# A change to a kernel

A Trainium2 kernel in raw Bass for eight cores. Each change is traced through the code before it is run; then its result is given, and at the end why.

## The inputs

From the reference program:

~~~python
D_MODEL = 1024
BATCH = 2
SEQ = 8192
DEPTH = 1
PLE_DIM = 256
D_MIX = D_MODEL
RET_HEADS = 4
RET_HEAD_DIM = 128
RET_WIDTH = RET_HEADS * RET_HEAD_DIM
RET_CHUNK = 128
MLA_HEADS = 8
MLA_NOPE_DIM = 64
MLA_ROPE_DIM = 32
MLA_QK_DIM = MLA_NOPE_DIM + MLA_ROPE_DIM
MLA_V_DIM = 64
MLA_Q_LORA = 384
MLA_KV_LORA = 256
Q_BLOCK = 128
IN_COLS = 4 * RET_WIDTH + MLA_Q_LORA + MLA_KV_LORA + MLA_ROPE_DIM
D_FF = ((8 * D_MODEL // 3 + 255) // 256) * 256
ROPE_BASE = 10000.0
EPS = 1e-6
def setup_inputs(seed: int = 0) -> dict:
    key = jax.random.key(seed)
    ks = jax.random.split(key, 24)
    L = DEPTH
    def nrm(k, shape, fan_in):
        return jax.random.normal(k, shape, jnp.float32) * (fan_in ** -0.5)
    def gain(k, shape):
        return 1.0 + 0.05 * jax.random.normal(k, shape, jnp.float32)
    return {
        "x": jax.random.normal(ks[0], (BATCH, SEQ, D_MODEL), jnp.float32),
        "p": jax.random.normal(ks[1], (DEPTH, BATCH, SEQ, PLE_DIM), jnp.float32),
        "positions": jnp.broadcast_to(jnp.arange(SEQ, dtype=jnp.int32)[None], (BATCH, SEQ)),
        "pre_mix_norm": gain(ks[2], (L, D_MODEL)),
        "w_in": nrm(ks[3], (L, D_MODEL, IN_COLS), D_MODEL),
        "ret_gn_w": gain(ks[4], (L, RET_WIDTH)),
        "mla_q_norm": gain(ks[5], (L, MLA_Q_LORA)),
        "w_uq": nrm(ks[6], (L, MLA_Q_LORA, MLA_HEADS * MLA_QK_DIM), MLA_Q_LORA),
        "mla_kv_norm": gain(ks[7], (L, MLA_KV_LORA)),
        "w_ukv": nrm(ks[8], (L, MLA_KV_LORA, MLA_HEADS * (MLA_NOPE_DIM + MLA_V_DIM)), MLA_KV_LORA),
        "w_o": nrm(ks[9], (L, D_MIX, D_MODEL), D_MIX),
        "post_mix_norm": gain(ks[10], (L, D_MODEL)),
        "pre_ffn_norm": gain(ks[11], (L, D_MODEL)),
        "w_gate": nrm(ks[12], (L, D_MODEL, D_FF), D_MODEL),
        "w_up": nrm(ks[13], (L, D_MODEL, D_FF), D_MODEL),
        "w_down": nrm(ks[14], (L, D_FF, D_MODEL), D_FF),
        "post_ffn_norm": gain(ks[15], (L, D_MODEL)),
        "w_ple_proj": nrm(ks[16], (L, PLE_DIM, D_MODEL), PLE_DIM),
        "ple_norm": gain(ks[17], (L, D_MODEL)),
        "w_ple_gate": nrm(ks[18], (L, D_MODEL, D_MODEL), D_MODEL),
        "b_ple_gate": 0.02 * jax.random.normal(ks[19], (L, D_MODEL), jnp.float32),
    }
~~~

## The kernel

This version passes the check below. Parts that the changes do not touch are left out, as marked.

~~~python
import contextlib
import math
import numpy as np
import concourse.bass as bass
import concourse.mybir as mybir
from concourse.bass_utils import run_bass_kernel_spmd
F32 = mybir.dt.float32
BF16 = mybir.dt.bfloat16
I32 = mybir.dt.int32
AF = mybir.ActivationFunctionType
ALU = mybir.AluOpType
D = 1024
S = 8192
NBLK = 64
NG = 8
NCH = 16
NOWN = 16
INC = 2720
# ... lines 19 to 25 left out
class Arena:
# ... lines 27 to 29 left out
        self.top = 0
    def f32(self, cols):
        off = self.top
        self.top += cols
        assert self.top <= self.n, ("arena overflow", self.top, self.n)
        return self.t[:, off:off + cols]
    def bf(self, cols):
        return self.f32((cols + 1) // 2).bitcast(BF16)[:, 0:cols]
# ... lines 38 to 40 left out
    def __init__(self, e, sem, start=0):
        self.e = e
        self.sem = sem
# ... lines 44 to 49 left out
def build_program():
    nc = bass.Bass("TRN2", target_bir_lowering=False)
    def din(name, shape, dt=F32):
        return nc.dram_tensor(name, shape, dt, kind="ExternalInput").ap()
    x_all = din("x_all", [S, D])
    x_turned = din("x_turned", [NCH, 128, 8, 512])
    p_own = din("p_own", [NOWN * 128, 256])
    pos_all = din("pos_all", [128, NBLK], I32)
    chunk_end = din("chunk_end", [128, 8])
# ... lines 59 to 65 stand in the diff
    w_uq = din("w_uq", [384, 768])
    mla_kv_norm = din("mla_kv_norm", [256])
    w_ukv = din("w_ukv", [256, 1024])
    w_o = din("w_o", [D, D])
    post_mix_norm = din("post_mix_norm", [D])
    pre_ffn_norm = din("pre_ffn_norm", [D])
    w_gate = din("w_gate", [D, DFF])
    w_up = din("w_up", [D, DFF])
    w_down = din("w_down", [DFF, D])
# ... lines 75 to 84 left out
    def sem(name):
        return es.enter_context(nc.semaphore(name))
    A = Arena(es.enter_context(nc.sbuf_tensor("arena", [128, ACOLS], F32))[:, :], ACOLS)
    PS = es.enter_context(nc.psum_tensor("ps", [128, 4096], F32))[:, :]
    banks = [PS[:, i * 512:(i + 1) * 512] for i in range(8)]
    pairs = [PS[:, i * 1024:(i + 1) * 1024] for i in range(4)]
# ... lines 91 to 93 left out
    ident = A.bf(128)
# ... lines 95 to 110 left out
    cqnT = A.bf(3 * 2048)
    KT_A = A.bf(S)
    retT = A.bf(4 * 2048)
    m_ph12 = A.top
    m_attw = m_ph12 + 8192
    ck3 = ckvnT.rearrange("p (k t) -> p k t", k=2)
    cq3 = cqnT.rearrange("p (k t) -> p k t", k=3)
    rt3 = retT.rearrange("p (k t) -> p k t", k=4)
    w_in_sb = A.bf(8 * INC)
    w_in3 = w_in_sb.rearrange("p (k n) -> p k n", k=8)
    pmn = A.f32(8)
    XT = [A.bf(4096).rearrange("p (k t) -> p k t", k=8) for _ in range(2)]
    XS = [A.f32(1024) for _ in range(2)]
# ... lines 124 to 160 left out
    geps = [A.f32(4) for _ in range(2)]
# ... lines 162 to 164 left out
    Rsel = A.bf(512)
    ckvn = [A.bf(1024) for _ in range(2)]
    krs = [A.f32(128) for _ in range(2)]
    kr1 = A.f32(128)
    kr2 = A.f32(128)
# ... lines 170 to 176 stand in the diff
    che3 = che.rearrange("p (a s) -> p a s", a=2)
# ... lines 178 to 184 stand in the diff
    g_trig, a_trig, a_sx, v_st, a_sd, v_xr = sem("g_trig"), sem("a_trig"), sem("a_sx"), sem("v_st"), sem("a_sd"), sem("v_xr")
    p_rk, p_rv, p_ck, p_rq, p_rg, p_cq = sem("p_rk"), sem("p_rv"), sem("p_ck"), sem("p_rq"), sem("p_rg"), sem("p_cq")
    v_rk, v_ve, a_vm, v_ck, v_rq, v_cqn, v_pt = (sem("v_rk"), sem("v_ve"), sem("a_vm"), sem("v_ck"), sem("v_rq"),
                                                 sem("v_cqn"), sem("v_pt"))
    a_rc, a_rcq, a_sg, a_tc, a_tk, a_qk, a_gn, a_cq, a_ro = (sem("a_rc"), sem("a_rcq"), sem("a_sg"), sem("a_tc"), sem("a_tk"),
                                                             sem("a_qk"), sem("a_gn"), sem("a_cq"), sem("a_ro"))
    g_kb, g_qb, g_kr, g_T, g_ro, v_R = sem("g_kb"), sem("g_qb"), sem("g_kr"), sem("g_T"), sem("g_ro"), sem("v_R")
# ... lines 192 to 225 stand in the diff
        e.wait_ge(g_const, 1)
        def proj(n, c0, ncols, bank):
            xt = XT[(n // 4) % 2]
            t = slice((n % 4) * 128, (n % 4 + 1) * 128)
            for kc in range(8):
                ins = e.matmul(bank[:, 0:ncols], lhsT=xt[:, kc, t], rhs=w_in3[:, kc, c0:c0 + ncols], start=(kc == 0), stop=(kc == 7))
            return ins
        def project(n):
            c, s = n // 4, n % 4
            if s == 0:
                e.wait_ge(d_xT[c % 2], 16 * (c // 2 + 1))
            if s == 0:
                k0 = 0
                if c >= 1:
                    e.wait_ge(v_pt, c)
            elif s == 1:
                k0 = 6
                e.wait_ge(v_ck, 4 * c + 1)
            elif s == 2:
                k0 = 9
                e.wait_ge(v_cqn, c + 1)
            else:
                k0 = 13
                e.wait_ge(v_rk, 4 * c + 3)
            proj(n, 512, 512, banks[k0 % 4]).then_inc(p_rk, 1)
            if s == 0:
                if c >= 1:
                    e.wait_ge(v_rk, 4 * c)
            elif s == 1:
                e.wait_ge(v_rq, c + 1)
            elif s == 2:
                e.wait_ge(v_rk, 4 * c + 2)
            else:
                e.wait_ge(v_ve, 4 * c + 3)
            proj(n, 1024, 512, banks[(k0 + 1) % 4]).then_inc(p_rv, 1)
            if s == 0:
                if c >= 1:
                    e.wait_ge(v_ve, 4 * c)
            elif s == 1:
                e.wait_ge(a_sg, c + 1)
            elif s == 2:
                e.wait_ge(v_ve, 4 * c + 2)
            else:
                e.wait_ge(v_ck, 4 * c + 3)
            proj(n, 2432, 288, banks[(k0 + 2) % 4]).then_inc(p_ck, 1)
            if s == 0:
                if c >= 1:
                    e.wait_ge(v_ck, 4 * c)
                proj(n, 0, 512, banks[3]).then_inc(p_rq, 1)
                e.wait_ge(v_rk, 4 * c + 1)
                proj(n, 1536, 512, banks[0]).then_inc(p_rg, 1)
                e.wait_ge(v_ve, 4 * c + 1)
                proj(n, 2048, 384, banks[1]).then_inc(p_cq, 1)
        def update(n):
            c, s = n // 4, n % 4
            e.wait_ge(g_kb, n + 1)
            e.wait_ge(v_ve, n + 1)
# ... lines 283 to 287 left out
            if s >= 1:
                e.wait_ge(a_vm, 3 * c + s)
# ... lines 290 to 334 left out
        def turn_cq(c):
# ... lines 336 to 338 left out
            for k in range(3):
                ins = e.transpose(out=t6[:, k * 128:(k + 1) * 128], in_=cqn[:, k * 128:(k + 1) * 128], identity=ident)
            ins.then_inc(p_tcq, 1)
        def turn_out(c):
            t6 = banks[6].bitcast(BF16)
            e.wait_ge(a_cq, min(c + 2, NCH))
            e.wait_ge(g_ro, c + 1)
# ... lines 346 to 356 stand in the diff
                turn_latent(c - 1)
            if s == 1:
                if c >= 1:
# ... lines 360 to 369 left out
        e.wait_ge(g_pad, 1)
        e.wait_ge(a_pad, 4)
        for ib in range(NOWN):
            ins = e.transpose(out=banks[ib // 4][:, (ib % 4) * 128:(ib % 4 + 1) * 128], in_=pad[:, ib, :], identity=identf)
            if ib % 4 == 3:
                ins.then_inc(p_pad, 1)
        e.wait_ge(a_tc, NCH)
        turn_out(NCH - 1)
    def act_stage1(e):
        ca.e = e
        e.wait_ge(d_misc, 64)
# ... lines 381 to 385 left out
        def squares(n):
            e.wait_ge(d_x[n % 2], 16 * (n // 2 + 1))
            e.activation(out=XS[n % 2], in_=XS[n % 2], func=AF.Square, accum_out=xss[:, n:n + 1]).then_inc(a_sx, 1)
        def tables(c):
            t = CS[c % 2]
            e.wait_ge(g_trig, c + 1)
            if c >= 2:
                e.wait_ge(v_rk, 4 * c - 4)
                e.wait_ge(v_rq, c - 1)
                e.wait_ge(g_kr, c - 1)
            e.activation(out=t[:, 0:320], in_=TD, func=AF.Sin, scale=-2 * PI)
            e.activation(out=t[:, 320:640], in_=TC_, func=AF.Sin, scale=-2 * PI).then_inc(a_trig, 1)
# ... lines 398 to 412 stand in the diff
            ca.settle()
            bank = banks[(2, 8, 11, 15)[s] % 4]
            ca.mark(e.activation(out=junk[:, 0:256], in_=bank[:, 0:256], func=AF.Square, accum_out=css[:, n:n + 1]))
            ca.settle()
            e.activation(out=csd[:, n:n + 1], in_=css[:, n:n + 1], func=AF.Sqrt, bias=xep[:, n:n + 1], scale=1.0 / 256).then_inc(a_rc, 1)
            if s >= 1:
                e.wait_ge(v_ve, n + 1)
                if s == 3:
                    e.wait_ge(p_u, n - 1)
                e.activation(out=VM[s % 2], in_=VE[s], func=AF.Copy, scale=bef[:, (c % 2) * 4 + s:(c % 2) * 4 + s + 1]).then_inc(a_vm, 1)
# ... lines 423 to 425 left out
            if s == 0:
                e.wait_ge(p_cq, c + 1)
                ca.mark(e.activation(out=junk[:, 0:384], in_=banks[1][:, 0:384], func=AF.Square, accum_out=qst[:, 3 * c:3 * c + 1]))
                ca.settle()
                e.activation(out=qst[:, 3 * c + 1:3 * c + 2], in_=qst[:, 3 * c:3 * c + 1], func=AF.Sqrt, bias=xep[:, n:n + 1], scale=1.0 / 384).then_inc(a_rcq, 1)
# ... lines 431 to 433 left out
                e.activation(out=SGT[c % 2], in_=banks[0], func=AF.Silu, scale=xr[:, n:n + 1]).then_inc(a_sg, 1)
                if c + 1 < NCH:
                    tables(c + 1)
                if c >= 1:
                    e.wait_ge(p_tc, c)
                    e.copy(out=ck3[:, :, (c - 1) * 512:c * 512], in_=banks[6].bitcast(BF16).rearrange("p (k t) -> p k t", k=2)).then_inc(a_tc, 1)
                    e.wait_ge(p_tk, c)
                    e.copy(out=KT_A[64:128, (c - 1) * 512:c * 512], in_=banks[7].bitcast(BF16)[64:128, 0:512]).then_inc(a_tk, 1)
# ... lines 442 to 446 left out
            if s == 2:
                e.wait_ge(p_tcq, c + 1)
                e.copy(out=cq3[:, :, c * 128:(c + 1) * 128], in_=banks[6].bitcast(BF16)[:, 0:384].rearrange("p (k t) -> p k t", k=3)).then_inc(a_cq, 1)
# ... lines 450 to 456 left out
        e.copy(out=ck3[:, :, (c - 1) * 512:c * 512], in_=banks[6].bitcast(BF16).rearrange("p (k t) -> p k t", k=2)).then_inc(a_tc, 1)
        e.wait_ge(p_tk, c)
        e.copy(out=KT_A[64:128, (c - 1) * 512:c * 512], in_=banks[7].bitcast(BF16)[64:128, 0:512]).then_inc(a_tk, 1)
        e.wait_ge(p_ck, NB)
        e.wait_ge(p_cq, NCH)
        e.wait_ge(g_kr, NCH)
        for lo, src, f in ((64, Cq3, SM_SCALE), (80, Cq3, SM_SCALE), (96, Sq3, -SM_SCALE), (112, Sq3, SM_SCALE)):
            e.activation(out=pad[:, :, lo:lo + 16], in_=src, func=AF.Copy, scale=f).then_inc(a_pad, 1)
# ... lines 465 to 468 left out
    def dve_stage1(e):
        cv.e = e
        e.wait_ge(d_pos, 16)
        e.wait_ge(d_misc, 64)
        e.tensor_copy(out=pos_f, in_=pos_i).then_inc(v_pos, 1)
        e.tensor_scalar(out=inv80, in0=inv80, scalar1=1.0 / (2 * PI), scalar2=None, op0=ALU.mult).then_inc(v_pos, 1)
        e.wait_ge(a_const, 1)
        e.tensor_scalar(out=dk, in0=dk, scalar1=128.0 ** -0.5, scalar2=None, op0=ALU.mult)
        e.tensor_scalar(out=gg, in0=gg, scalar1=EPS, scalar2=None, op0=ALU.mult).then_inc(v_const, 1)
        def row_stats(c):
            q = slice(4 * c, 4 * c + 4)
            a = c % 2
            e.wait_ge(a_sx, 4 * c + 4)
            e.wait_ge(v_const, 1)
            if c >= 2:
                e.wait_ge(v_ve, 4 * c - 4)
# ... lines 485 to 491 left out
            e.tensor_tensor(out=dkr[a].rearrange("p (s h) -> p s h", s=4), in0=dk4[:, a, :, :], in1=xr2[:, q].unsqueeze(2).to_broadcast([128, 4, 4]),
                            op=ALU.mult).then_inc(v_st, 1)
        def row_scale(c):
            q = slice(4 * c, 4 * c + 4)
            e.wait_ge(a_sd, c + 1)
# ... lines 497 to 518 left out
        def group_norm(c):
# ... lines 520 to 524 left out
            for h in range(4):
                ins = e.tensor_scalar(out=yn[:, h * 128:(h + 1) * 128], in0=banks[7][:, h * 128:(h + 1) * 128],
                                      scalar1=gnst[:, 24 + 2 * h:25 + 2 * h], scalar2=gnst[:, 40 + h:41 + h], op0=ALU.subtract, op1=ALU.mult)
            ins.then_inc(v_yn, 1)
        def carry_on(c):
            e.wait_ge(p_u, 4 * c + 4)
            e.wait_ge(g_T, c + 1)
            if c >= 1:
                e.wait_ge(p_y, c)
# ... lines 534 to 541 stand in the diff
            c, s = n // 4, n % 4
            t = CS[c % 2]
            rk, rv, ck = [banks[((0, 6, 9, 13)[s] + i) % 4] for i in range(3)]
            e.wait_ge(a_trig, c + 1)
            e.wait_ge(p_rk, n + 1)
            if n >= 2:
                e.wait_ge(g_kb, n - 1)
            rope_products(rk, t, s, KT1[n % 2], KT2[n % 2]).then_inc(v_rk, 1)
            e.wait_ge(p_rv, n + 1)
# ... lines 551 to 555 left out
            e.tensor_tensor(out=ve_of(n).rearrange("p (h d) -> p h d", h=4), in0=rv.rearrange("p (h d) -> p h d", h=4),
                            in1=dkr[c % 2][:, s * 4:s * 4 + 4].unsqueeze(2).to_broadcast([128, 4, 128]), op=ALU.mult).then_inc(v_ve, 1)
# ... lines 558 to 567 left out
            e.tensor_scalar(out=krs[c % 2][:, s * 32:(s + 1) * 32], in0=ck[:, 256:288], scalar1=xr[:, n:n + 1], scalar2=None, op0=ALU.mult).then_inc(v_ck, 1)
            if s == 0:
                e.wait_ge(p_rq, c + 1)
                if c >= 1:
                    e.wait_ge(g_qb, c)
                e.wait_ge(g_trig, min(c + 2, NCH))
                rope_products(banks[3], t, 0, QT1, QT2).then_inc(v_rq, 1)
# ... lines 575 to 579 left out
                e.tensor_scalar(out=cqn, in0=banks[1][:, 0:384], scalar1=qst[:, 3 * c + 2:3 * c + 3], scalar2=None, op0=ALU.mult).then_inc(v_cqn, 1)
                if c >= 1:
                    carry_on(c - 1)
            if s == 2:
# ... lines 584 to 590 left out
                e.tensor_tensor(out=PT.rearrange("p (h c) -> p h c", h=4), in0=banks[0].rearrange("p (h c) -> p h c", h=4),
                                in1=cmask.unsqueeze(1).to_broadcast([128, 4, 128]), op=ALU.mult).then_inc(v_pt, 1)
            if s == 3 and c + 1 < NCH:
                row_scale(c + 1)
        carry_on(NCH - 1)
        group_stats(NCH - 1)
        group_norm(NCH - 1)
        for b in range(4):
# ... lines 599 to 604 stand in the diff
        for kc in range(3):
            cv.mark(e.tensor_scalar(out=wq4[:, kc, :, 0:96], in0=wq4[:, kc, :, 0:96], scalar1=qn[:, kc:kc + 1], scalar2=None, op0=ALU.mult))
        cv.settle()
        for kc in range(3):
            e.tensor_copy(out=wq4[:, kc, :, 96:112], in_=wq4[:, kc, :, 80:96])
# ... lines 610 to 617 stand in the diff
            cg.mark(e.memset(gam[:, h * 128:(h + 1) * 128], math.exp(512 * RET_LOGG[h])))
        cg.mark(e.memset(krst, 0.0))
# ... lines 620 to 624 left out
        e.tensor_copy(out=ident, in_=identf).then_inc(g_const, 1)
# ... lines 626 to 628 left out
        def turns(c):
            if c >= 1:
                e.wait_ge(a_trig, c)
# ... lines 632 to 649 left out
            e.tensor_tensor(out=TD, in0=TD, in1=TB, op=ALU.subtract).then_inc(g_trig, 1)
        def rope_key(c):
# ... lines 652 to 669 left out
            e.tensor_tensor(out=k5[:, :, :, 0, :], in0=a4[:, :, 0, :].unsqueeze(2).to_broadcast([128, 4, 2, 16]),
                            in1=b4[:, :, 0, :].unsqueeze(2).to_broadcast([128, 4, 2, 16]), op=ALU.subtract)
            e.tensor_tensor(out=k5[:, :, :, 1, :], in0=a4[:, :, 1, :].unsqueeze(2).to_broadcast([128, 4, 2, 16]),
                            in1=b4[:, :, 1, :].unsqueeze(2).to_broadcast([128, 4, 2, 16]), op=ALU.add).then_inc(g_kr, 1)
        def gated(c):
            e.wait_ge(v_yn, c + 1)
            e.wait_ge(a_sg, c + 1)
            if c >= 1:
# ... lines 678 to 683 stand in the diff
            if s == 0 and c >= 1:
                rope_key(c - 1)
            e.wait_ge(v_rk, n + 1)
# ... lines 687 to 691 left out
            if s == 0:
                if c >= 1 and c + 1 < NCH:
                    e.wait_ge(p_ck, 4 * c)
                    e.dma_start(out=XT[(c + 1) % 2], in_=x_turned[c + 1]).then_inc(d_xT[(c + 1) % 2], 16)
                e.wait_ge(v_rq, c + 1)
# ... lines 697 to 699 left out
            if s == 1:
                if c >= 1:
                    e.wait_ge(v_R, c)
                e.tensor_tensor(out=Tt, in0=Rst, in1=gam, op=ALU.mult).then_inc(g_T, 1)
# ... lines 704 to 707 left out
        rope_key(NCH - 1)
        e.wait_ge(p_ck, NB)
        e.wait_ge(p_cq, NCH)
        e.memset(pad[:, :, 0:64], SM_SCALE).then_inc(g_pad, 1)
        for k in range(2):
            for t in range(2):
                e.dma_start(out=wkv4[:, k, t, :].rearrange("p (h d) -> p h d", h=8),
                            in_=w_ukv[k * 128:(k + 1) * 128, :].rearrange("p (h t d) -> p h t d", h=8, t=2)[:, :, t, :]).then_inc(d_aw, 16)
# ... lines 716 to 721 stand in the diff
        stage1.tensor(pe_stage1)
        stage1.scalar(act_stage1)
        stage1.vector(dve_stage1)
        stage1.gpsimd(pool_stage1)
    A.top = m_ph12
    mlaT = A.bf(4 * 2048)
    mla3 = mlaT.rearrange("p (k t) -> p k t", k=4)
    w_o_sb = A.bf(8 * 1024)
    w_o3 = w_o_sb.rearrange("p (k n) -> p k n", k=8)
# ... lines 731 to 747 stand in the diff
    E4 = m_E
    assert m_E6 - m_E >= 7 * 1408
    wg3 = A.t[:, m_carry:m_carry + 11264].bitcast(BF16).rearrange("p (k n) -> p k n", k=8)
    wu3 = A.t[:, E4:E4 + 11264].bitcast(BF16).rearrange("p (k n) -> p k n", k=8)
    w_o_src = w_o.rearrange("(k p) n -> p k n", p=128)
# ... lines 753 to 759 stand in the diff
        for g in range(NG):
            for kc in range(2 * g + 2):
                steps.append((h, g, kc))
    NT = len(steps)
# ... lines 764 to 836 stand in the diff
    def sp_stage2(e):
# ... lines 838 to 844 stand in the diff
        e.wait_ge(p_pv, 6 * PER)
        for k in range(0, 8, 4):
            e.dma_start(out=w_o3[:, k:k + 4, :], in_=w_o_src[:, k:k + 4, :]).then_inc(d_wo, 16)
        e.wait_ge(p_it, KV_MADE)
# ... lines 849 to 851 left out
        e.wait_ge(d_pf, 32)
# ... lines 853 to 855 left out
        e.wait_ge(v_it, MADE)
# ... lines 857 to 860 left out
        e.wait_ge(p_pv, 7 * PER)
        for k in range(4, 7):
            e.dma_start(out=wu3[:, k, :], in_=wu_src[:, k, :]).then_inc(d_wu, 16)
    def pe_stage2(e):
        seen = [0]
        def made(w):
# ... lines 867 to 940 stand in the diff
            e.wait_ge(p_it, w + 1)
            p4 = bank_of(w).rearrange("p (j a d) -> p j a d", j=4, a=2)
            e.copy(out=VS[0][:, 4 * i:4 * i + 4, 0:64], in_=p4[:, :, 0, :])
# ... lines 944 to 954 stand in the diff
            kind, h, i = items[w]
            e.wait_ge(p_it, w + 1)
            ps = bank_of(w)
            c = slice(i * 512, (i + 1) * 512)
            if kind == "k":
                e.tensor_copy(out=KTS[(2 * h) % 3][0:64, c], in_=ps[0:64, :])
                e.tensor_copy(out=KTS[(2 * h + 1) % 3][0:64, c], in_=ps[64:128, :]).then_inc(v_it, 1)
            elif kind == "v":
                p4 = ps.rearrange("p (j a d) -> p j a d", j=4, a=2)
                e.tensor_copy(out=VS[(2 * h) % 3][:, 4 * i:4 * i + 4, 0:64], in_=p4[:, :, 0, :])
                e.tensor_copy(out=VS[(2 * h + 1) % 3][:, 4 * i:4 * i + 4, 0:64], in_=p4[:, :, 1, :]).then_inc(v_it, 1)
            elif kind == "o":
# ... lines 967 to 978 stand in the diff
            e.tensor_tensor(out=OS[:, 2 * g:2 * g + 2, 64 * a:64 * a + 64], in0=acc3[:, :, 0:64], in1=rd.unsqueeze(2).to_broadcast([128, 2, 64]),
                            op=ALU.mult).then_inc(v_on, 1)
# ... lines 981 to 992 stand in the diff
        stage2.tensor(pe_stage2)
        stage2.scalar(act_stage2)
        stage2.vector(dve_stage2)
        stage2.gpsimd(pool_stage2)
    def at_f32(off, cols):
        assert off + cols <= ACOLS, ("arena overflow", off + cols)
# ... lines 999 to 1027 left out
    def sp_mix(e):
        e.dma_start(out=bc_post, in_=post_mix_norm.partition_broadcast(128)).then_inc(d_m3, 16)
        def rows(i):
# ... lines 1031 to 1033 left out
            e.dma_start(out=HX[i % NHX], in_=x_all[i * 512:i * 512 + 128, :]).then_inc(d_x3[i % NHX], 16)
# ... lines 1035 to 1075 left out
    def act_mix(e):
        ca.e = e
        def stat_h(j):
# ... lines 1079 to 1082 left out
            e.activation(out=st_h(j)[:, 2:3], in_=st_h(j)[:, 0:1], func=AF.Sqrt, bias=epsc, scale=1.0 / 1024).then_inc(a_rh, 1)
        def norm_h(j):
# ... lines 1085 to 1087 left out
            e.activation(out=HN[j % 2], in_=HX[j % NHX], func=AF.Copy, scale=st_h(j)[:, 3:4]).then_inc(a_hn, 1)
        for i in range(NOWN):
# ... lines 1090 to 1095 left out
            e.activation(out=st_m(i)[:, 2:3], in_=st_m(i)[:, 0:1], func=AF.Sqrt, bias=epsc, scale=1.0 / 1024).then_inc(a_rm, 1)
# ... lines 1097 to 1103 left out
    def dve_mix(e):
        cv.e = e
        e.wait_ge(d_m3, 16)
        e.wait_ge(d_pf, 32)
# ... lines 1108 to 1110 left out
        def turned(j):
# ... lines 1112 to 1114 left out
            e.tensor_tensor(out=HT[j % 2].rearrange("p (k t) -> p k t", k=8), in0=banks[4 + j % 2].bitcast(BF16).rearrange("p (k t) -> p k t", k=8),
                            in1=pfn.unsqueeze(2).to_broadcast([128, 8, 128]), op=ALU.mult).then_inc(v_hT, 1)
        for i in range(NOWN):
# ... lines 1118 to 1122 left out
            e.scalar_tensor_tensor(out=TM[i % 2], in0=pairs[i % 2], scalar=st_m(i)[:, 3:4], in1=bc_post, op0=ALU.mult, op1=ALU.mult).then_inc(v_mx, 1)
# ... lines 1124 to 1220 left out
    def pe_stage4(e):
# ... lines 1222 to 1280 left out
        for i in range(NOWN):
# ... lines 1282 to 1286 left out
            for half in range(2):
                c = slice(half * 512, (half + 1) * 512)
                ps = banks[2 * (i % 2) + half]
# ... lines 1290 to 1295 left out
    def act_stage4(e):
# ... lines 1297 to 1299 left out
        for q in range(4):
# ... lines 1301 to 1306 left out
            for b in range(4):
# ... lines 1308 to 1312 left out
                e.activation(out=st_d(n)[:, 2:3], in_=st_d(n)[:, 0:1], func=AF.Sqrt, bias=epsc, scale=1.0 / 1024).then_inc(a_rd, 1)
# ... lines 1314 to 1316 left out
                e.activation(out=st_e(n)[:, 2:3], in_=st_e(n)[:, 0:1], func=AF.Sqrt, bias=epsc, scale=1.0 / 1024).then_inc(a_re, 1)
# ... lines 1318 to 1329 left out
        for i in range(NOWN):
# ... lines 1331 to 1337 left out
            e.activation(out=GG[i % 2], in_=pairs[i % 2], func=AF.Sigmoid).then_inc(a_sg2, 1)
    def dve_stage4(e):
# ... lines 1340 to 1343 left out
        for q in range(4):
            if q >= 1:
                e.wait_ge(p_dn, 4 * q)
            for fc in range(NFC):
# ... lines 1348 to 1352 left out
                e.tensor_tensor(out=actT[:, fc, :], in0=SGM[n % 2], in1=banks[2 * (fc % 2) + 1], op=ALU.mult).then_inc(v_act, 1)
# ... lines 1354 to 1359 left out
            for b in range(4):
# ... lines 1361 to 1366 left out
                e.scalar_tensor_tensor(out=tmp4, in0=pairs[2 + b % 2], scalar=st_d(n)[:, 3:4], in1=bc_pf, op0=ALU.mult, op1=ALU.mult).then_inc(v_dn, 1)
# ... lines 1368 to 1372 left out
                e.scalar_tensor_tensor(out=enb if n < 12 else EN[n], in0=pairs[b % 2], scalar=st_e(n)[:, 3:4], in1=bc_ple, op0=ALU.mult, op1=ALU.mult).then_inc(v_en, 1)
# ... lines 1374 to 1380 left out
        for i in range(NOWN):
# ... lines 1382 to 1388 left out
            e.tensor_tensor(out=GG[i % 2], in0=GG[i % 2], in1=EN[i], op=ALU.mult).then_inc(v_g, 1)
# ... lines 1390 to 1433 left out
def _key_blocks(j):
    order = []
    for t, own in enumerate(_own_blocks(j)):
        order += [own] + [b for b in range(4 * t, 4 * t + 4) if b != own]
    return order
def core_rows(c):
    return c // 4, _own_blocks(c % 4)
def kernel(**inputs):
    x = np.ascontiguousarray(np.asarray(inputs["x"], dtype=np.float32))
    p = np.ascontiguousarray(np.asarray(inputs["p"], dtype=np.float32))[0]
    positions = np.asarray(inputs["positions"]).astype(np.int32)
# ... lines 1445 to 1450 stand in the diff
    in_maps = []
    owns = []
    for c in range(8):
        b, j = c // 4, c % 4
        blks = _own_blocks(j)
        owns.append((b, blks))
        rows = np.concatenate([np.arange(k * 128, (k + 1) * 128) for k in blks])
        keys = _key_blocks(j)
        xp = np.ascontiguousarray(x[b].reshape(NBLK, 128, D)[keys])
# ... lines 1460 to 1473 left out
        am = np.zeros((128, 8, 128), np.float32)
# ... lines 1475 to 1490 left out
        for k, blk in enumerate(blks):
            out[b, blk * 128:(blk + 1) * 128, :] = o[k * 128:(k + 1) * 128, :]
    return out
~~~

## The check

Each version is built for the chip and then run in the instruction-level simulator with its race detector on. The run must end, and the outputs must be finite and agree with the reference within bounds. A version can fail by a data race, a semaphore race, a deadlock, NaN or inf, wrong values, a read of memory that it has not written, or a refusal by the build. The simulator fills memory that was never written with NaN and refuses most reads of bytes that still belong to an earlier tile.

## Change 1, to the kernel above

~~~diff
--- before.py
+++ after.py
@@ -59,7 +59,7 @@
     before = din("before", [128, 8])
     amask = din("amask", [128, 8 * 128])
     rope_inv = din("rope_inv", [128, 80])
-    pre_mix_norm = din("pre_mix_norm", [D])
+    pre_mix_norm = din("pre_mix_norm", [128, 8])
     w_in = din("w_in", [D, INC])
     ret_gn_w = din("ret_gn_w", [512])
     mla_q_norm = din("mla_q_norm", [384])
@@ -170,7 +170,8 @@
     krst = A.bf(4 * 128)
     cqn = A.bf(384)
     ckv_f32 = ckvnT.bitcast(F32)
-    stg0 = [ckv_f32[:, i * INC:(i + 1) * INC] for i in range(3)]
+    NST0 = 6
+    stg0 = [ckv_f32[:, i * INC:(i + 1) * INC] for i in range(3)] + [t.bitcast(F32)[:, 0:INC] for t in (cqnT, KT_A, retT)]
     w_in_src = w_in.rearrange("(k p) n -> p k n", p=128)
     dk4 = dk.rearrange("p (a s h) -> p a s h", a=2, s=4)
     gg3 = gg.rearrange("p (a h) -> p a h", a=2)
@@ -178,7 +179,7 @@
     krst3 = krst.rearrange("p (s d) -> p s d", s=4)
     NB = NBLK
     d_misc, d_pos = sem("d_misc"), sem("d_pos")
-    d_w0 = [sem("d_w0_%d" % i) for i in range(3)]
+    d_w0 = [sem("d_w0_%d" % i) for i in range(NST0)]
     d_xT = [sem("d_xT%d" % i) for i in range(2)]
     d_x = [sem("d_x%d" % i) for i in range(2)]
     g_const, a_const, v_const, a_w, v_w, v_pos = sem("g_const"), sem("a_const"), sem("v_const"), sem("a_w"), sem("v_w"), sem("v_pos")
@@ -192,34 +193,39 @@
     p_u, p_tc, p_tk, p_y, p_tq, p_s, p_tcq, p_tro = (sem("p_u"), sem("p_tc"), sem("p_tk"), sem("p_y"), sem("p_tq"), sem("p_s"),
                                                      sem("p_tcq"), sem("p_tro"))
     v_gn, v_yn = sem("v_gn"), sem("v_yn")
-    d_aw, d_an, d_pf, g_pad, a_pad, p_pad = sem("d_aw"), sem("d_an"), sem("d_pf"), sem("g_pad"), sem("a_pad"), sem("p_pad")
+    d_am, d_aw, d_an, d_pf, g_pad, a_pad, p_pad = sem("d_am"), sem("d_aw"), sem("d_an"), sem("d_pf"), sem("g_pad"), sem("a_pad"), sem("p_pad")
     w_ukv_sb = A.t[:, m_attw:m_attw + 1024].bitcast(BF16)
     w_ukv3 = w_ukv_sb.rearrange("p (k n) -> p k n", k=2)
     wkv4 = w_ukv_sb.rearrange("p (k t n) -> p k t n", k=2, t=2)
     w_uq_sb = A.t[:, m_attw + 1024:m_attw + 2560].bitcast(BF16)
     wq4 = w_uq_sb.rearrange("p (k h d) -> p k h d", k=3, h=8)
     cs = A.t[:, m_attw + 2560:m_attw + 4608]
+    m_am = m_attw + 4608 + 3 * 2624 + 4096 + 2048
+    am = A.t[:, m_am:m_am + 512].bitcast(BF16)
     pad = A.t[:, m_ph12:m_ph12 + 2048].rearrange("p (b c) -> p b c", b=NOWN)
     def ve_of(n):
         return VE0[(n // 4) % 2] if n % 4 == 0 else VE[n % 4]
     def sp_stage1(e):
         e.dma_start(out=inv80, in_=rope_inv).then_inc(d_misc, 16)
-        e.dma_start(out=pmn, in_=pre_mix_norm.rearrange("(k p) -> p k", p=128), allow_slow_non_contiguous=True).then_inc(d_misc, 16)
+        e.dma_start(out=pmn, in_=pre_mix_norm).then_inc(d_misc, 16)
         e.dma_start(out=che, in_=chunk_end).then_inc(d_misc, 16)
         e.dma_start(out=bef, in_=before).then_inc(d_misc, 16)
         e.dma_start(out=pos_i, in_=pos_all).then_inc(d_pos, 16)
         for k in range(8):
-            if k >= 3:
-                j = k - 3
+            if k >= NST0:
+                j = k - NST0
                 e.wait_ge(a_w if j % 2 == 0 else v_w, j // 2 + 1)
-            e.dma_start(out=stg0[k % 3], in_=w_in_src[:, k, :]).then_inc(d_w0[k % 3], 16)
-            if k < 2:
-                e.dma_start(out=XS[k], in_=x_all[k * 128:(k + 1) * 128, :]).then_inc(d_x[k], 16)
+            e.dma_start(out=stg0[k % NST0], in_=w_in_src[:, k, :]).then_inc(d_w0[k % NST0], 16)
+            if k in (2, 5):
+                for n in (0, 1) if k == 2 else (2, 3):
+                    if n >= 2:
+                        e.wait_ge(a_sx, n - 1)
+                    e.dma_start(out=XS[n % 2], in_=x_all[n * 128:(n + 1) * 128, :]).then_inc(d_x[n % 2], 16)
         e.dma_start(out=kvn, in_=mla_kv_norm.rearrange("(k p) -> p k", p=128), allow_slow_non_contiguous=True).then_inc(d_an, 16)
         e.dma_start(out=qn, in_=mla_q_norm.rearrange("(k p) -> p k", p=128), allow_slow_non_contiguous=True).then_inc(d_an, 16)
         e.dma_start(out=gnw, in_=ret_gn_w.rearrange("(k p) -> p k", p=128), allow_slow_non_contiguous=True).then_inc(d_pf, 16)
         e.dma_start(out=pfn, in_=pre_ffn_norm.rearrange("(k p) -> p k", p=128), allow_slow_non_contiguous=True).then_inc(d_pf, 16)
-        for n in range(2, NB):
+        for n in range(4, NB):
             e.wait_ge(a_sx, n - 1)
             e.dma_start(out=XS[n % 2], in_=x_all[n * 128:(n + 1) * 128, :]).then_inc(d_x[n % 2], 16)
     def pe_stage1(e):
@@ -346,11 +352,21 @@
             for h in range(4):
                 ins = e.transpose(out=t6[:, h * 128:(h + 1) * 128], in_=ro[:, h * 128:(h + 1) * 128], identity=ident)
             ins.then_inc(p_tro, 1)
-        e.wait_ge(a_w, 4)
-        e.wait_ge(v_w, 4)
+        e.wait_ge(d_xT[0], 16)
+        for kc in range(8):
+            e.wait_ge(a_w if kc % 2 == 0 else v_w, kc // 2 + 1)
+            for b, (c0, ncols) in enumerate(((512, 512), (1024, 512), (2432, 288), (0, 512))):
+                ins = e.matmul(banks[b][:, 0:ncols], lhsT=XT[0][:, kc, 0:128], rhs=w_in3[:, kc, c0:c0 + ncols], start=(kc == 0), stop=(kc == 7))
+                if kc == 7:
+                    ins.then_inc((p_rk, p_rv, p_ck, p_rq)[b], 1)
+        e.wait_ge(v_rk, 1)
+        proj(0, 1536, 512, banks[0]).then_inc(p_rg, 1)
+        e.wait_ge(v_ve, 1)
+        proj(0, 2048, 384, banks[1]).then_inc(p_cq, 1)
         for n in range(NB):
             c, s = n // 4, n % 4
-            project(n)
+            if n >= 1:
+                project(n)
             if n >= 1:
                 update(n - 1)
             if s == 0 and c >= 1:
@@ -398,15 +414,18 @@
         def deviation(c):
             e.wait_ge(v_st, c + 1)
             e.activation(out=xsd[:, 4 * c:4 * c + 4], in_=xv[:, 4 * c:4 * c + 4], func=AF.Sqrt).then_inc(a_sd, 1)
-        for n in range(2):
+        tables(0)
+        for k in range(0, 8, 2):
+            if k == 4:
+                squares(0)
+                squares(1)
+            e.wait_ge(d_w0[k % NST0], 16 * (k // NST0 + 1))
+            e.activation(out=w_in3[:, k, :], in_=stg0[k % NST0], func=AF.Copy, scale=pmn[:, k:k + 1]).then_inc(a_w, 1)
+        for n in range(2, 4):
             squares(n)
-        for k in range(0, 8, 2):
-            e.wait_ge(d_w0[k % 3], 16 * (k // 3 + 1))
-            e.activation(out=w_in3[:, k, :], in_=stg0[k % 3], func=AF.Copy, scale=pmn[:, k:k + 1]).then_inc(a_w, 1)
-        for n in range(2, 6):
+        deviation(0)
+        for n in range(4, 6):
             squares(n)
-        tables(0)
-        deviation(0)
         for n in range(NB):
             c, s = n // 4, n % 4
             e.wait_ge(p_ck, n + 1)
@@ -534,8 +553,8 @@
             e.tensor_tensor(out=Rsel, in0=Tt, in1=banks[5], op=ALU.add)
             e.tensor_tensor(out=Rst, in0=Tt, in1=banks[4], op=ALU.add).then_inc(v_R, 1)
         for k in range(1, 8, 2):
-            e.wait_ge(d_w0[k % 3], 16 * (k // 3 + 1))
-            e.tensor_scalar(out=w_in3[:, k, :], in0=stg0[k % 3], scalar1=pmn[:, k:k + 1], scalar2=None, op0=ALU.mult).then_inc(v_w, 1)
+            e.wait_ge(d_w0[k % NST0], 16 * (k // NST0 + 1))
+            e.tensor_scalar(out=w_in3[:, k, :], in0=stg0[k % NST0], scalar1=pmn[:, k:k + 1], scalar2=None, op0=ALU.mult).then_inc(v_w, 1)
         row_stats(0)
         row_scale(0)
         for n in range(NB):
@@ -599,6 +618,7 @@
             e.wait_ge(p_pad, b + 1)
             e.tensor_copy(out=cs[:, b * 512:(b + 1) * 512], in_=banks[b])
         e.wait_ge(d_an, 32)
+        e.wait_ge(d_am, 16)
         e.wait_ge(d_aw, 16 * 7)
         for kc in range(2):
             e.tensor_scalar(out=w_ukv3[:, kc, :], in0=w_ukv3[:, kc, :], scalar1=kvn[:, kc:kc + 1], scalar2=None, op0=ALU.mult)
@@ -610,8 +630,7 @@
             e.tensor_copy(out=wq4[:, kc, :, 112:128], in_=wq4[:, kc, :, 64:80])
     def pool_stage1(e):
         cg.e = e
-        for c in range(2):
-            e.dma_start(out=XT[c], in_=x_turned[c]).then_inc(d_xT[c], 16)
+        e.dma_start(out=XT[0], in_=x_turned[0]).then_inc(d_xT[0], 16)
         cg.mark(e.memset(ones_t, 1.0))
         cg.mark(e.memset(epsc, EPS))
         for h in range(4):
@@ -678,6 +697,8 @@
                 e.wait_ge(p_tro, c)
             e.tensor_tensor(out=ro, in0=yn, in1=SGT[c % 2], op=ALU.mult).then_inc(g_ro, 1)
         turns(0)
+        e.wait_ge(v_w, 3)
+        e.dma_start(out=XT[1], in_=x_turned[1]).then_inc(d_xT[1], 16)
         turns(1)
         for n in range(NB):
             c, s = n // 4, n % 4
@@ -716,6 +737,11 @@
         for k in range(3):
             e.dma_start(out=wq4[:, k, :, 0:96],
                         in_=w_uq[k * 128:(k + 1) * 128, :].rearrange("p (h d) -> p h d", h=8)).then_inc(d_aw, 16)
+        e.wait_ge(v_rq, NCH)
+        e.wait_ge(a_trig, NCH)
+        e.wait_ge(a_vm, 3 * NCH)
+        e.wait_ge(a_sd, NCH)
+        e.dma_start(out=am, in_=amask).then_inc(d_am, 16)
         gated(NCH - 1)
     with nc.Block() as stage1:
         stage1.sync(sp_stage1)
@@ -731,17 +757,18 @@
     m_E = A.top
     assert m_E == m_attw
     A.f32(4608)
-    V_2 = A.bf(NBLK * 96)
-    V_0 = A.bf(NBLK * 96)
+    V_2 = A.bf(NBLK * 82)
+    V_0 = A.bf(NBLK * 82)
     m_E6 = A.top
-    V_1 = A.bf(NBLK * 96)
+    V_1 = A.bf(NBLK * 82)
     VS = [v.rearrange("p (b d) -> p b d", b=NBLK) for v in (V_0, V_1, V_2)]
     KT_B = A.bf(S)
     QT = A.bf(2 * 2048)
     QT3 = QT.rearrange("p (a t) -> p a t", a=2)
-    am = A.bf(8 * 128)
+    assert A.top == m_am
+    A.f32(512)
     am3 = am.rearrange("p (i q) -> p i q", i=8)
-    PTS = [A.bf(1024) for _ in range(3)]
+    PTS = [A.bf(1024) for _ in range(4)]
     OS = A.bf(NOWN * 128).rearrange("p (b d) -> p b d", b=NOWN)
     rden = A.f32(4)
     KTS = [KT_A, KT_B, w_o_sb]
@@ -753,7 +780,7 @@
     wg_src = w_gate.rearrange("(k p) n -> p k n", p=128)
     wu_src = w_up.rearrange("(k p) n -> p k n", p=128)
     d_wo, d_wg, d_wu, g_wo = sem("d_wo"), sem("d_wg"), sem("d_wu"), sem("g_wo")
-    d_am, d_kr, g_ones, v_am, a_it = sem("d_am"), [sem("d_kr%d" % i) for i in range(2)], sem("g_ones"), sem("v_am"), sem("a_it")
+    d_kr, g_ones, a_it, v_mk = [sem("d_kr%d" % i) for i in range(2)], sem("g_ones"), sem("a_it"), sem("v_mk")
     p_it, v_it, p_sc, a_exp, p_pv, v_on = sem("p_it"), sem("v_it"), sem("p_sc"), sem("a_exp"), sem("p_pv"), sem("v_on")
     steps = []
     for h in range(8):
@@ -764,73 +791,62 @@
     PER = NT // 8
     def first_step(h, g):
         return PER * h + g * (g + 1)
-    UNITS = {"k": 2, "v": 4, "q": 3, "o": 1}
-    COST = {"k": 216, "v": 116, "q": 216, "o": 130}
     def width(t):
         h, g, kc = steps[t]
         return 128 if kc == 2 * g + 1 else 256
+    def diagonal(t):
+        h, g, kc = steps[t]
+        return kc >= 2 * g
     def needed_at(it):
         kind, h, i = it
         if kind == "q":
-            return max(0, first_step(h, 2 * i) - 2)
-        g = i // 2
-        t = first_step(2 * h, g) + i
-        return max(0, t - 2) if kind == "k" else t
+            return first_step(h, 2 * i) - 3
+        t = first_step(2 * h, i // 2) + i
+        return t - 3 if kind == "k" else t + 1
     order = []
     for hp in range(4):
-        mine = []
+        start = 0 if hp == 0 else PER * (2 * hp - 1)
         for c in range(16):
             if c % 4 == 0:
-                mine.append(("q", 2 * hp, c // 4))
-            mine += [("k", hp, c), ("v", hp, c)]
-        start = 0 if hp == 0 else PER * (2 * hp - 1) - 1
-        order += [(needed_at(it), start, it) for it in mine]
+                order.append((needed_at(("q", 2 * hp, c // 4)), start, ("q", 2 * hp, c // 4)))
+            order += [(needed_at((kind, hp, c)), start, (kind, hp, c)) for kind in "kv"]
         order += [(needed_at(("q", 2 * hp + 1, c)), PER * 2 * hp, ("q", 2 * hp + 1, c)) for c in range(4)]
         for g in range(NG):
-            t = first_step(2 * hp + 1, g + 1) + 1
-            order.append((t + 20, min(t, NT - 1), ("o", hp, g)))
-    order.sort(key=lambda o: (min(o[0], NT + 40), o[1]))
-    PRO = 5
-    items = [o[2] for o in order[:PRO]]
-    assert sorted(items) == sorted([("q", 0, 0), ("k", 0, 0), ("v", 0, 0), ("k", 0, 1), ("v", 0, 1)])
-    waiting = order[PRO:]
-    units_at = [[] for _ in range(NT)]
-    spare = 0.0
-    half_done = None
-    for t in range(NT):
-        n2 = width(min(t + 2, NT - 1))
-        h2, g2, kc2 = steps[min(t + 2, NT - 1)]
-        pe = 4 * (n2 * 0.43 + (57 if kc2 >= 2 * g2 else 0)) + (232 if width(t) == 256 else 116)
-        spare = min(max(spare, -100.0), 150.0) + 0.9 * ((915 if width(t) == 256 else 490) - pe)
-        while True:
-            if half_done is None:
-                ready_now = [o for o in waiting if o[1] <= t]
-                if not ready_now:
-                    break
-                o = ready_now[0]
-                if spare <= 0 and o[0] > t + 4 and not (t == NT - 1):
-                    break
-                waiting.remove(o)
-                items.append(o[2])
-                half_done = [o, 0]
-            o, u = half_done
-            if u > 0 and spare <= 0 and o[0] > t + 4 and t < NT - 1:
+            t = first_step(2 * hp + 1, g + 1) + 2
+            order.append((t + 24, t, ("o", hp, g)))
+    order.sort(key=lambda o: (o[0], o[1]))
+    items = [("q", 0, 0), ("k", 0, 0), ("v", 0, 0), ("k", 0, 1), ("v", 0, 1)]
+    PRO = len(items)
+    waiting = [o for o in order if o[2] not in items]
+    items_at = [[] for _ in range(NT + 4)]
+    since = 9
+    for t in range(NT + 4):
+        since += 1
+        for _ in range(2):
+            able = [o for o in waiting if o[1] <= t]
+            if not able:
                 break
-            units_at[t].append((len(items) - 1, u))
-            spare -= COST[o[2][0]]
-            half_done = [o, u + 1] if u + 1 < UNITS[o[2][0]] else None
-    assert not waiting and half_done is None
+            need, start, it = able[0]
+            busy = t < NT and (diagonal(t) or (t + 1 < NT and diagonal(t + 1)))
+            pace = 2 if it[0] == "o" or need < t + 14 or it[1] in (3, 6, 7) else 3
+            if need <= t + 2 or t >= NT or (since >= pace and not busy):
+                waiting.remove(able[0])
+                items_at[t].append(len(items))
+                items.append(it)
+                since = 0
+            else:
+                break
+    assert not waiting
     NIT = len(items)
-    place = {it: w + 1 for w, it in enumerate(items)}
     by_act = [w for w in range(PRO) if items[w][0] == "v"]
     count = [w + 1 - len([x for x in by_act if x <= w]) for w in range(NIT)]
-    place = {it: count[w - 1] for it, w in place.items()}
+    place = {it: count[w] for w, it in enumerate(items)}
     MADE = max(w for it, w in place.items() if it[0] != "o")
     KV_MADE = max(w for w, it in enumerate(items) if it[0] in "kv") + 1
+    global DBG
+    DBG=(items_at,items,steps,place,needed_at,KV_MADE,MADE)
     def bank_of(w):
-        return banks[w] if w < 4 else banks[6 + w % 2]
-    def finished_at(t):
-        return [w for w, u in units_at[t] if u + 1 == UNITS[items[w][0]]]
+        return banks[w] if w < PRO else banks[7]
     def last(t):
         h, g, kc = steps[t]
         return kc == 2 * g + 1
@@ -838,7 +854,6 @@
         for i in range(2):
             e.dma_start(out=KTS[i + 1][64:128, :], in_=KT_A[64:128, :]).then_inc(d_kr[i], 16)
     def pool_stage2(e):
-        e.dma_start(out=am, in_=amask).then_inc(d_am, 16)
         for v in VS:
             ins = e.memset(v[:, :, 64:65], 1.0)
         ins.then_inc(g_ones, 1)
@@ -867,74 +882,76 @@
             if w > seen[0]:
                 e.wait_ge(v_it, w)
                 seen[0] = w
-        def unit(w, u):
+        def item(w):
             kind, h, i = items[w]
-            if u == 0:
-                if w >= 6:
-                    made(count[w - 2])
-                if kind == "o":
-                    e.wait_ge(v_on, 8 * (2 * h + 1) + i + 1)
+            if w > PRO:
+                made(count[w - 1])
+            if kind == "o":
+                e.wait_ge(v_on, 8 * (2 * h + 1) + i + 1)
             ps = bank_of(w)
             if kind == "k":
-                ins = e.matmul(ps, lhsT=wkv4[:, u, 0, 128 * h:128 * h + 128], rhs=ck3[:, u, i * 512:(i + 1) * 512], start=(u == 0), stop=(u == 1))
+                for kc in range(2):
+                    ins = e.matmul(ps, lhsT=wkv4[:, kc, 0, 128 * h:128 * h + 128], rhs=ck3[:, kc, i * 512:(i + 1) * 512], start=(kc == 0), stop=(kc == 1))
             elif kind == "v":
-                t = slice((4 * i + u) * 128, (4 * i + u + 1) * 128)
-                for kc in range(2):
-                    ins = e.matmul(ps[:, u * 128:(u + 1) * 128], lhsT=ck3[:, kc, t], rhs=wkv4[:, kc, 1, 128 * h:128 * h + 128], start=(kc == 0), stop=(kc == 1))
+                for j in range(4):
+                    t = slice((4 * i + j) * 128, (4 * i + j + 1) * 128)
+                    for kc in range(2):
+                        ins = e.matmul(ps[:, j * 128:(j + 1) * 128], lhsT=ck3[:, kc, t], rhs=wkv4[:, kc, 1, 128 * h:128 * h + 128], start=(kc == 0), stop=(kc == 1))
             elif kind == "o":
                 for b in range(2):
                     ins = e.transpose(out=ps.bitcast(BF16)[:, b * 128:(b + 1) * 128], in_=OS[:, 2 * i + b, :], identity=ident)
             else:
-                ins = e.matmul(ps, lhsT=wq4[:, u, h, :], rhs=cq3[:, u, i * 512:(i + 1) * 512], start=(u == 0), stop=(u == 2))
-            if u + 1 == UNITS[kind]:
-                ins.then_inc(p_it, 1)
+                for kc in range(3):
+                    ins = e.matmul(ps, lhsT=wq4[:, kc, h, :], rhs=cq3[:, kc, i * 512:(i + 1) * 512], start=(kc == 0), stop=(kc == 2))
+            ins.then_inc(p_it, 1)
         def scores(t):
             h, g, kc = steps[t]
-            if t >= 2:
-                e.wait_ge(a_exp, t - 1)
             made(place[("q", h, g // 2)])
             made(place[("k", h // 2, kc)])
             if t in (PER, 2 * PER):
                 e.wait_ge(d_kr[h - 1], 16)
-            ps = pairs[t % 2]
+            if t >= 3:
+                e.wait_ge(a_exp, t - 2)
+            ps = pairs[t % 3]
             n = width(t)
             q = slice((g + 1) * 256 - n, (g + 1) * 256)
             for j in range(4):
                 blk = 4 * kc + j
-                c0 = j * n
-                ins = e.matmul(ps[:, c0:c0 + n], lhsT=KTS[h % 3][:, blk * 128:(blk + 1) * 128], rhs=QT3[:, h % 2, q], start=True, stop=(kc < 2 * g))
-                if kc >= 2 * g:
-                    ins = e.matmul(ps[:, c0:c0 + 128], lhsT=ident, rhs=am3[:, blk - 8 * g, :], start=False, stop=True)
+                ins = e.matmul(ps[:, j * n:(j + 1) * n], lhsT=KTS[h % 3][:, blk * 128:(blk + 1) * 128], rhs=QT3[:, h % 2, q], start=True, stop=True)
             ins.then_inc(p_sc, 1)
         def values(t):
             h, g, kc = steps[t]
             r = 8 * h + g
-            if kc == 0 and r >= 2:
-                e.wait_ge(v_on, r - 1)
+            if kc == 0 and r >= 1:
+                e.wait_ge(v_on, r)
             if ("v", h // 2, kc) not in [items[w] for w in by_act]:
                 made(place[("v", h // 2, kc)])
-            e.wait_ge(a_exp, t + 1)
+            if diagonal(t):
+                e.wait_ge(v_mk, 2 * r + kc - 2 * g + 1)
             n = width(t)
-            acc = banks[4 + r % 2]
             for j in range(4):
                 for b in range(2 - n // 128, 2):
-                    ins = e.matmul(acc[:, b * 128:b * 128 + 65], lhsT=PTS[t % 3][:, j * n + b * 128 + n - 256:j * n + b * 128 + n - 128],
+                    ins = e.matmul(banks[6][:, b * 128:b * 128 + 65], lhsT=PTS[t % 4][:, j * n + b * 128 + n - 256:j * n + b * 128 + n - 128],
                                    rhs=VS[h % 3][:, 4 * kc + j, 0:65], start=(kc == 0 and j == 0 and b == 0), stop=(last(t) and j == 3))
             ins.then_inc(p_pv, 1)
         for w in range(PRO):
-            for u in range(UNITS[items[w][0]]):
-                unit(w, u)
-        e.wait_ge(v_am, 1)
+            item(w)
         e.wait_ge(g_ones, 1)
         scores(0)
         e.wait_ge(a_it, len(by_act))
         scores(1)
-        for t in range(NT):
-            if t + 2 < NT:
-                scores(t + 2)
-            values(t)
-            for w, u in units_at[t]:
-                unit(w, u)
+        scores(2)
+        for t in range(NT + 4):
+            if t + 3 < NT:
+                scores(t + 3)
+            if t == NT - 1:
+                e.wait_ge(a_exp, NT - 1)
+            if t == NT:
+                e.wait_ge(a_exp, NT)
+            if 1 <= t <= NT:
+                values(t - 1)
+            for w in items_at[t]:
+                item(w)
     def act_stage2(e):
         for w in by_act:
             kind, h, i = items[w]
@@ -944,11 +961,11 @@
             e.copy(out=VS[1][:, 4 * i:4 * i + 4, 0:64], in_=p4[:, :, 1, :]).then_inc(a_it, 1)
         e.activation(out=junk[:, 0:1], in_=epsc, func=AF.Exp)
         for t in range(NT):
+            if t >= 4:
+                e.wait_ge(p_pv, t - 3)
             e.wait_ge(p_sc, t + 1)
-            if t >= 3:
-                e.wait_ge(p_pv, t - 2)
             n = 4 * width(t)
-            e.activation(out=PTS[t % 3][:, 0:n], in_=pairs[t % 2][:, 0:n], func=AF.Exp).then_inc(a_exp, 1)
+            e.activation(out=PTS[t % 4][:, 0:n], in_=pairs[t % 3][:, 0:n], func=AF.Exp).then_inc(a_exp, 1)
     def dve_stage2(e):
         cv.e = e
         def item(w):
@@ -967,12 +984,18 @@
                 e.tensor_copy(out=mla3[:, h, i * 256:(i + 1) * 256], in_=ps.bitcast(BF16)[:, 0:256]).then_inc(v_it, 1)
             else:
                 e.tensor_tensor(out=QT3[:, h % 2, c], in0=ps, in1=cs[:, c], op=ALU.mult).then_inc(v_it, 1)
+        def mask(t):
+            h, g, kc = steps[t]
+            e.wait_ge(a_exp, t + 1)
+            n = width(t)
+            p3 = PTS[t % 4][:, 0:4 * n].rearrange("p (j q) -> p j q", j=4)[:, :, 0:128]
+            e.tensor_tensor(out=p3, in0=p3, in1=am3[:, 4 * (kc - 2 * g):4 * (kc - 2 * g) + 4, :], op=ALU.mult).then_inc(v_mk, 1)
         def normalise(t):
             h, g, kc = steps[t]
             r = 8 * h + g
             a = h % 2
             e.wait_ge(p_pv, t + 1)
-            acc3 = banks[4 + r % 2][:, 0:256].rearrange("p (b d) -> p b d", b=2)
+            acc3 = banks[6][:, 0:256].rearrange("p (b d) -> p b d", b=2)
             rd = rden[:, 2 * (r % 2):2 * (r % 2) + 2]
             cv.mark(e.reciprocal(out=rd.unsqueeze(2), in_=acc3[:, :, 64:65]))
             cv.settle()
@@ -981,12 +1004,12 @@
         for w in range(PRO):
             if w not in by_act:
                 item(w)
-        e.wait_ge(d_am, 16)
-        e.tensor_scalar(out=am, in0=am, scalar1=1.0, scalar2=30000.0, op0=ALU.subtract, op1=ALU.mult).then_inc(v_am, 1)
-        for t in range(NT):
-            if last(t):
-                normalise(t)
-            for w in finished_at(t):
+        for t in range(NT + 4):
+            if t < NT and diagonal(t):
+                mask(t)
+            if 1 <= t <= NT and last(t - 1):
+                normalise(t - 1)
+            for w in items_at[t]:
                 item(w)
     with nc.Block() as stage2:
         stage2.sync(sp_stage2)
@@ -1445,6 +1468,7 @@
     wnames = ["pre_mix_norm", "w_in", "ret_gn_w", "mla_q_norm", "w_uq", "mla_kv_norm", "w_ukv", "w_o", "post_mix_norm",
               "pre_ffn_norm", "w_gate", "w_up", "w_down", "post_ffn_norm", "w_ple_proj", "ple_norm", "w_ple_gate", "b_ple_gate"]
     W = {n: np.ascontiguousarray(np.asarray(inputs[n], dtype=np.float32)[0]) for n in wnames}
+    W["pre_mix_norm"] = np.ascontiguousarray(W["pre_mix_norm"].reshape(8, 128).T)
     if "nc" not in _NC_CACHE:
         _NC_CACHE["nc"] = build_program()
     nc = _NC_CACHE["nc"]
~~~

### Trace

1. The hunks, in order.
 - `pre_mix_norm` becomes [128, 8], and the host transposes it.
 - `stg0` goes from 3 slots to 6, adding cqnT, KT_A and retT; `d_w0` gets 6 semaphores.
 - `am` moves into stage 1 at `m_am`, loaded under `d_am`.
 - SP reorders the x loads.
 - PE's first block is interleaved by kc over banks 0-3.
 - ACT reorders tables, squares and weights; DVE's `k % 3` becomes `k % NST0`.
 - Pool delays XT[1] and issues the `am` DMA.
 - V tiles shrink from 96 to 82 columns; PTS grows from 3 to 4.
 - Items become whole and use bank 7; scores use `pairs[t % 3]`; the accumulator is bank 6.
 - Masking becomes a DVE multiply with `v_mk`; waits in scores and values change.

2. Does the host layout match? `reshape(8, 128).T` gives [p, k] = w[128k + p], which is what `(k p) -> p k` gave. It matches.

3. Staging sizes: ckvnT's three slots are as before. cqnT has 3072 fp32 columns, KT_A 4096 and retT 4096, against 2720. For k=6, `j = 0` waits `a_w` 1 and reuses slot 0; for k=7, `j = 1` waits `v_w` 1. The readers wait `16 * (k // 6 + 1)`: 16, then 32 for k=6 and 7. The printed later writes of cqnT and KT_A follow PE turns, and PE has waited for all of `a_w` 4 and `v_w` 4. Closed.

4. Can the start deadlock? SP at k=5 waits `a_sx` 1 and 2 before k=6. ACT runs tables(0), k=0, k=2, then squares(0) and squares(1), whose loads were issued at k=2. So `a_sx` reaches 2 without k=6. `tables(0)` waits `g_trig` 1, from Pool's turns(0), which precedes Pool's `v_w` 3 wait; that wait needs only k=5, issued before SP's wait. `row_stats(0)` needs `a_sx` 4, reached before `deviation(0)`. No cycle.

5. PE's first block: four groups sit in four separate banks, each with its own `start=(kc == 0)`, so no group clears another's bits (the Trainium skill, PSUM: the zero region is one bank by the quadrants written). Odd kc waits `v_w` kc//2+1, even kc `a_w`. The following rg waits `v_rk` 1 and cq waits `v_ve` 1, as project(0) did. `project(n)` is then skipped for n=0 only. Sound.

6. Space for `am`: `m_am` = m_attw + 4608 + 7872 + 4096 + 2048. NBLK*82 bf16 is 2624 fp32 columns, so `A.top == m_am` holds. `m_E6 - m_E` = 4608 + 5248 = 9856 = 7*1408, and the assert holds with equality. What stage 1 keeps under `am` lies in left-out lines; the waits on `v_rq`, `a_trig`, `a_vm` and `a_sd` look chosen for it, but it cannot be settled. The casting DMA is issued from gpsimd, which the Trainium skill (DMA) requires for a cast. DVE's `d_am` 16 wait precedes stage 2's reads.

7. Mask meaning: formerly (am-1)*30000 was added; now exp is multiplied by am, which is 0 or 1. Index `4 * (kc - 2 * g) + j` equals the old `blk - 8 * g`. For n=256 the first 128 of each j are masked, as before. `v_mk` target `2 * r + kc - 2 * g + 1`: two diagonal steps per round, so r=0 gives 1 and 2. Agrees.

8. Does an item come too late for its user? PER = 72 and NT = 576. scores(t) runs at iteration t-3 ahead of that iteration's items. At t=0, k2 (need 1) and k3 (need 2) are placed; t=1: q1 (need 3); t=3: v2 (need 5); t=4: v3; t=5: k4 (need 7); t=6: k5. scores(4) at iteration 1 finds k2; scores(6) at iteration 3 finds q1; values(4) at iteration 5 finds v2. Forcing at need-2 leaves an iteration. The last o item starts at 578, within NT+4 = 580. No stall follows from these.

9. PSUM in stage 2: prologue items use banks 0-4. scores(0) waits for q and k (banks 0, 1); scores(1) waits `a_it` 2 and k1 (banks 2, 3); scores(2) uses banks 4, 5, and bank 4 is drained by `a_it` 2. Items from w=5 use bank 7, with `made(count[w - 1])` from w=6. Bank 6 is guarded by `v_on` r at kc==0. The pairs are guarded by `a_exp` t-2, meaning exp(t-3) finished. Closed.

10. PTS reuse: ACT waits `p_pv` t-3 before writing slot t%4, so values(t-4) has finished. That direction holds. K, V and QT rewrites start at PER*(2hp-1) or PER*2hp, after the last scores or values of the old head in PE order. Closed.

11. Who orders values(t) after exp(t)? The removed line is `e.wait_ge(a_exp, t + 1)` in `values`. In the new loop, iteration t runs scores(t+3), which waits `a_exp` t+1, and then values(t-1), which needs `a_exp` t. In the middle, t=100: scores(103) waits 101 and values(99) needs 100. Covered.

12. The tail. The guard is `if t + 3 < NT`, so the last scores call is scores(575) at t=572, which waits `a_exp` 573.
 - t=573: values(572) needs 573. Covered.
 - t=574: values(573) needs 574. No scores call; the special waits are `t == NT - 1` (575) and `t == NT` (576) only. The greatest value PE has waited for is 573, that is exp(0) to exp(572).
 - t=575: `a_exp` 575 is waited and values(574) needs 575. Covered.
 - t=576: 576. Covered.

13. Could another wait cover values(573)? steps[573] = (7, 7, 13), and `kc >= 2 * g` is 13 >= 14, false, so `v_mk` is not waited. kc is not 0, so no `v_on` wait. Its `made` on the v item concerns a DVE copy made earlier. An item issued at t=573 or before waits on DVE work that precedes mask(574), the first DVE instruction to wait on `a_exp` past 573; the earlier mask, of round (7, 6), is long before. An o item's `v_on` concerns rounds up to (7, 6). So nothing carries exp(573)'s completion to PE.

14. The consequence: PE reads `PTS[1]` (573 % 4 = 1) in values(573) while ACT's `activation(out=PTS[573 % 4]...)` is unordered with it. The Trainium skill (architecture) says engines run in parallel and synchronise only through semaphores.

15. Weighing: step 12's missing order is fixed in the instruction streams on every schedule, so a race detector should report it whatever the timing. Step 6's unseen layout could only add a similar race earlier. The forecast is a data race on PTS near the end of the attention stage, between ACT's exp of step 573 and PE's values of step 573.

Verdict before the run: it fails with a data race (chance of passing: 6 in 100).

### Result

The version failed with a data race.

~~~text
RaceCondition: Single-core race (core 0)
READ(arena) without proper synchronization with prior op WRITE(arena) which is Activation instruction #1027, but this READ is only synchronized with Activation instructions through #1026.
Prior Instruction I-17953 : ACT Activation out=[dt.bfloat16@arena_set+98340:[[106368, 128], [1, 1024]]] in=[dt.float32@ps_set:[[4096, 128], [1, 1024]], 0, 1, 0] func=ActivationFunctionType.Exp  update:S[a_exp]++1
Current Instruction I-16199 :  PE Matmult out=[dt.float32@ps_set+3072:[[4096, 128], [1, 65]]] in=[dt.bfloat16@arena_set+83020:[[106368, 128], [1, 65]], dt.bfloat16@arena_set+98340:[[106368, 128], [1, 128]]] start_tensor_calc=False stop_tensor_calc=False tile_size=(128, 128) tile_position=(0, 0) 
~~~

## Trying a fix

Step 12 of the trace found this. Exp output 98340 is PTS[1], pairs offset 0 is `pairs[0]`, PE output 3072 is bank 6, and 83020 is block 52 of V_1: head 7, kc 13, step 573. PE's #1026 is exp(572). Iteration 574 needs `a_exp` 574.

~~~diff
--- before.py
+++ after.py
@@ -945,8 +945,6 @@
             if t + 3 < NT:
                 scores(t + 3)
-            if t == NT - 1:
-                e.wait_ge(a_exp, NT - 1)
-            if t == NT:
-                e.wait_ge(a_exp, NT)
+            if NT - 3 < t <= NT:
+                e.wait_ge(a_exp, t)
             if 1 <= t <= NT:
                 values(t - 1)
~~~

Iterations 574, 575 and 576 now wait for `a_exp` 574, 575 and 576 before values(573), values(574) and values(575), and earlier iterations are covered by scores(t + 3). No deadlock follows: scores(573) to scores(575) are already issued, and their exps need at most `p_pv` 572, reached at iteration 572. No space or count changes. The remaining risk is a fault in the later stages or in left-out lines, where the moved V, `am` and PTS regions are reused. Chance of passing: 88 in 100.

The patched version passed the check.

The run confirms that adding the t = 574 wait removes the race; the patched version was not run on a chip. It cures the fault and gives up no part of the change. The waits at 575 and 576 add no order beyond `v_mk`, whose masks already wait for `a_exp`. "earlier iterations are covered by scores(t + 3)" is false at 573: scores(575), called at 572, covers it. No other printed place needs mending.

## Why change 1 failed

Before the change, `e.wait_ge(a_exp, t + 1)` in `values` put each PE read of PTS behind its own exp. Once it is gone, some other wait has to carry that order to PE at each step. For step 573 none does: the last `scores` call waits only for `a_exp` 573, and values(573) needs 574. The rule comes from the message and from the Trainium skill's architecture page, where engines are ordered only by semaphores: a chip could read old probabilities from step 569 (not run).

The trace in hindsight. Steps 11 to 13 decided it, and they hold. Recounts agree: PER 72, the items of iterations 0 to 6, the last o item at 578, 9856 = 7*1408, and `v_mk` 1 and 2 for r = 0. Step 6 left open what stage 1 keeps under `am`, in left-out lines; the patched version keeps that placement, so the simulator check settles it there, and nothing about a chip. The run showed no second fault.

To carry over. When a wait on a producer is removed because a look-ahead call further on in the same loop already covers it, run the iterations after that call's guard turns false, one by one. Compare the count last waited for with the count each consumer needs, including consumers that skip the extra waits.
